# A change to a kernel

A Trainium2 kernel in Tile for eight cores. Each change is traced through the code before it is run; then its result is given, and at the end why.

## The inputs

From the reference program:

~~~python
D_MODEL = 1024
BATCH = 1
SEQ = 512
DEPTH = 1
DEC_BATCH = 1
DEC_SEQ = 1024
PAST_LEN = 128
HEAD_DIM = 64
ATTN_HEADS = 8
ATTN_WIDTH = ATTN_HEADS * HEAD_DIM
DILATION_PATTERNS = ((128, 1), (512, 4), (2048, 16))
ATTN_BLOCK = 64
ROPE_THETA = 10000.0
GLA_HEADS = 4
GLA_DK = 64
GLA_DV = 128
GLA_KW = GLA_HEADS * GLA_DK
GLA_VW = GLA_HEADS * GLA_DV
GLA_GATE_RANK = 16
GLA_TAU = 16.0
GLA_CHUNK = 64
MIX_WIDTH = ATTN_WIDTH + GLA_VW
D_FF = -(-8 * D_MODEL // (3 * 256)) * 256
EPS = 1e-6
MASK_VALUE = -1e30
SPLIT_SIZES = (ATTN_WIDTH, ATTN_WIDTH, ATTN_WIDTH, GLA_KW, GLA_KW, GLA_VW, GLA_VW, GLA_GATE_RANK, GLA_GATE_RANK)
IN_COLS = sum(SPLIT_SIZES)
kernel_name = "hybrid_dilated_attn_gla_encoder"
_drawn_inputs = setup_float32
def setup_float32(seed: int = 0) -> dict:
    key = jax.random.key(0)
    ks = jax.random.split(key, 16)
    f32 = jnp.float32
    nrm = lambda k, shape, scale: jax.random.normal(k, shape, f32) * scale
    return {
        "x_prompt": nrm(ks[0], (BATCH, SEQ, D_MODEL), 1.0),
        "x_sample": nrm(ks[1], (DEC_BATCH, DEC_SEQ, D_MODEL), 1.0),
        "norm1_g": 1.0 + nrm(ks[2], (DEPTH, D_MODEL), 0.02),
        "w_in": nrm(ks[3], (DEPTH, D_MODEL, IN_COLS), D_MODEL ** -0.5),
        "gate_up_fwd": nrm(ks[4], (DEPTH, GLA_GATE_RANK, GLA_KW), GLA_GATE_RANK ** -0.5),
        "gate_bias_fwd": nrm(ks[5], (DEPTH, GLA_KW), 0.1),
        "gate_up_bwd": nrm(ks[6], (DEPTH, GLA_GATE_RANK, GLA_KW), GLA_GATE_RANK ** -0.5),
        "gate_bias_bwd": nrm(ks[7], (DEPTH, GLA_KW), 0.1),
        "gla_norm_g": 1.0 + nrm(ks[8], (DEPTH, GLA_VW), 0.02),
        "w_out": nrm(ks[9], (DEPTH, MIX_WIDTH, D_MODEL), MIX_WIDTH ** -0.5),
        "norm2_g": 1.0 + nrm(ks[10], (DEPTH, D_MODEL), 0.02),
        "w_gate": nrm(ks[11], (DEPTH, D_MODEL, D_FF), D_MODEL ** -0.5),
        "w_up": nrm(ks[12], (DEPTH, D_MODEL, D_FF), D_MODEL ** -0.5),
        "w_down": nrm(ks[13], (DEPTH, D_FF, D_MODEL), D_FF ** -0.5),
        "final_norm_g": 1.0 + nrm(ks[14], (D_MODEL,), 0.02),
    }
def setup_float32(seed=0):
    import zlib
    import numpy as np
    out = dict(_drawn_inputs(seed))
    spreads = {}
    factors = {'norm1_g': 3.055,
     'gate_bias_fwd': 3.949,
     'gate_bias_bwd': 4.168,
     'gla_norm_g': 6.898,
     'norm2_g': 4.208,
     'final_norm_g': 2.873}
    for name, (base, spread) in spreads.items():
        noise = np.random.default_rng([zlib.crc32(name.encode()), seed]).standard_normal(out[name].shape)
        drawn = base * np.exp(spread * noise) if base else spread * noise
        out[name] = jnp.asarray(drawn.astype(out[name].dtype))
    for name, factor in factors.items():
        out[name] = (out[name] * factor).astype(out[name].dtype)
    return out
def setup_inputs():
    return {k: jnp.asarray(v).astype(jnp.bfloat16) for k, v in setup_float32(0).items()}
~~~

## The kernel

This version passes the check below. Parts that the changes do not touch are left out, as marked.

~~~python
import numpy as np
import concourse.bass as bass
from concourse import mybir
from concourse.libnrt import (TRN2_NUM_CORES_PER_NODE, PhysicalAddress, get_dma_mask_from_physical,
                              logical_to_physical_core_id)
BF = mybir.dt.bfloat16
F32 = mybir.dt.float32
AF = mybir.ActivationFunctionType
OP = mybir.AluOpType
AX = mybir.AxisListType
EPS = 1e-6
NEG = -1e30
def input_shard_spec():
    return {}
def _route(arm):
    rank = arm.logical % 8
    dst = logical_to_physical_core_id(arm.logical - rank, arm.node_id_4, trn_type="TRN2")
    assert dst // 8 == arm.pa.phys // 8
    return rank, PhysicalAddress.from_phys(dst), get_dma_mask_from_physical(arm.pa.phys, dst)
def _arrivals(arm):
    base = arm.logical - arm.logical % 8
    phys = [logical_to_physical_core_id(base + r, arm.node_id_4, trn_type="TRN2") for r in range(8)]
    return sum(bin(get_dma_mask_from_physical(p, phys[0])).count("1") for p in phys)
def _tables():
# ... lines 25 to 29 left out
    for base in (0, 64):
# ... lines 31 to 34 left out
    b1 = np.where(np.abs(w - s) <= 64, 0.0, NEG)
    b4 = np.zeros((2, 128, 256))
# ... lines 37 to 40 left out
        b4[h] = np.where(m == 0, NEG, np.log(np.maximum(m, 1)))
    b4 = b4.transpose(1, 0, 2).reshape(128, 512)
# ... lines 43 to 53 left out
    for r in range(8):
        pos = np.concatenate([64 * r + np.arange(64), 64 * (15 - r) + np.arange(64),
                              32 * r + np.arange(32), 32 * (15 - r) + np.arange(32)])
        ang = pos[None, :].astype(np.float32) * np.tile(inv, 4)[:, None]
        rope.append(np.concatenate([np.cos(ang), np.sin(ang)], 1))
    return const, tri, np.stack(rope).astype(ml_dtypes.bfloat16)
def kernel(tc, ins, outs):
# ... lines 61 to 69 left out
    grp = [list(range(8))]
    from contextlib import ExitStack
    es = ExitStack()
    with es:
        wt = es.enter_context(tc.sbuf_pool(name="wt", bufs=1))
        ps = es.enter_context(tc.psum_pool(name="ps", bufs=2))
        bp = es.enter_context(tc.sbuf_pool(name="bp", bufs=1))
        def bank(tag):
            return ps.tile([128, 512], F32, tag=tag, name=tag)
        W0, G0, X0, D0 = 0, 18432, 63488, 113664
        def at_(shape, dt, off, name):
            return wt.tile(shape, dt, offset=off, name=name)
        sendQ = at_([64, 8, 576], BF, W0, "sendQ")
        sendGV = at_([128, 8, 576], BF, W0 + 9216, "sendGV")
        wout = at_([128, 8, 1024], BF, W0, "wout")
        GW = (768, 768, 640, 640)
        goff = [0, 12288, 24576, 34816]
        gcol = [0, 768, 1536, 2176]
        wg = [at_([128, 8, GW[c]], BF, G0 + goff[c], f"wg{c}") for c in range(4)]
        wi = {}
        off = X0
        for n, wd, c0 in (("q", 512, 0), ("k", 512, 512), ("v", 512, 1024), ("vg", 512, 2048), ("og", 512, 2560),
                          ("qg", 256, 1536), ("kg", 256, 1792)):
# ... lines 93 to 97 left out
        og = at_([128, 4, 192], F32, X0 + 45056, "og")
        osq = at_([128, 4, 192], BF, X0 + 48128, "osq")
        qT = at_([65, 1536], BF, D0, "qT")
        kT = at_([65, 1536], BF, D0 + 3072, "kT")
        vaT = at_([64, 1536], BF, D0 + 6144, "vaT")
        Vn = at_([128, 12, 128], BF, D0 + 9216, "Vn")
        Vc = at_([128, 12, 128], BF, D0 + 12288, "Vc")
        recvQ = at_([64, 8, 576], BF, D0 + 15360, "recvQ")
        st = at_([128, 32, 128], BF, D0 + 15360, "st")
        recvGV = at_([128, 8, 576], BF, D0 + 24576, "recvGV")
# ... lines 108 to 112 left out
        kn = at_([128, 8, 128], BF, D0 + 33792, "kn")
        vgn = at_([128, 8, 128], BF, D0 + 35840, "vgn")
        knp = at_([64, 8, 128], BF, D0 + 37888, "knp")
        vgp = at_([64, 8, 128], BF, D0 + 39936, "vgp")
        wdn = [at_([128, 2, 1024], BF, D0 + 4096 * k, f"wdn{k}") for k in range(11)]
        csa = bp.tile([128, 256], BF, name="csa")
        csb = bp.tile([128, 896], BF, name="csb")
        ident, rot = csa[:, 0:128], csa[:, 128:256]
        b1, b4, fold = csb[:, 0:256], csb[:, 256:768], csb[:, 768:896]
        tri = bp.tile([128, 192], BF, name="tri")
        rope = bp.tile([128, 2, 192], BF, name="rope")
        gr = bp.tile([28, 128], BF, name="gr")
        gv = bp.tile([128, 28], F32, name="gv")
        g1, g2, gfin, gg = gv[:, 0:8], gv[:, 8:16], gv[:, 16:24], gv[:, 24:28]
        xo0 = bp.tile([128, 1024], BF, name="xo0")
        xo1 = bp.tile([64, 1024], BF, name="xo1")
        xnT = bp.tile([128, 8, 192], BF, name="xnT")
        smask = bp.tile([128, 4, 192], BF, name="smask")
        ones = bp.tile([128, 128], BF, name="ones")
        mhalf = bp.tile([128, 1], F32, name="mhalf")
        epst = bp.tile([128, 1], F32, name="epst")
        wr32 = bp.tile([128, 8, 32], BF, name="wr32")
        rT = bp.tile([65, 192], BF, name="rT")
        upz = bp.tile([65, 4, 128], BF, name="upz")
        sendD = bp.tile([128, 8, 4], F32, name="sendD")
        recvD = bp.tile([128, 8, 4], F32, name="recvD")
        stT = bp.tile([128, 8, 128], F32, name="stT")
        sog = bp.tile([128, 4, 192], BF, name="sog")
        recvA = bp.tile([64, 8, 192], BF, name="recvA")
        recvG = bp.tile([128, 8, 192], BF, name="recvG")
        sendA = at_([64, 8, 192], BF, D0 + 41984, "sendA")
        sendG = bp.tile([128, 8, 192], BF, name="sendG")
        rg = bp.tile([128, 4, 192], F32, name="rg")
        osg = bp.tile([128, 4, 192], BF, name="osg")
        mixG = bp.tile([128, 4, 192], BF, name="mixG")
# ... lines 148 to 154 left out
        def load_wi(n, i):
            t, c = wi[n, i]
            return nc.sync.dma_start(t[:], w_in[:, :, c:c + 256])
        def after(dma, behind):
            tc.add_manual_dep(dma.ins, behind.ins.name, mybir.DependencyInfo(mybir.DependencyClass.Sync, mybir.DependencyReason.DATA),
                              reason="load behind the exchange")
# ... lines 161 to 165 left out
        nc.gpsimd.memset(rT[64:65, :], 1.0)
# ... lines 167 to 173 left out
        nc.sync.dma_start(rope[:].rearrange("p a t -> p (a t)"), t_rope[bass.ds(pid, 1)].rearrange("o p c -> p (o c)"))
        for n, i in (("k", 0), ("k", 1), ("v", 0), ("v", 1), ("qg", 0), ("kg", 0), ("vg", 0), ("vg", 1)):
# ... lines 176 to 183 left out
        def load_gu(name, c, behind):
            dst = (wg if name == "w_gate" else wu)[c]
            src = ins[name][0].rearrange("(k p) c -> p k c", p=128)
            for k in range(0, 8, 4):
                after(nc.sync.dma_start(dst[:, k:k + 4, :], src[:, k:k + 4, gcol[c]:gcol[c] + GW[c]]), behind)
        nc.gpsimd.memset(smask[:], 1.0)
        nc.gpsimd.memset(smask[:, :, 0:128:64], 0.0)
        nc.gpsimd.memset(smask[:, :, 128:192:32], 0.0)
        nc.gpsimd.memset(kT[64:65, :], 1.0)
        nc.gpsimd.memset(Vn[:, :, 64:128], 1.0)
        nc.gpsimd.memset(Vc[:, :, 64:128], 1.0)
        nc.gpsimd.memset(sendGV[0:64, 1:8:2, 0:384], 0.0)
        nc.gpsimd.memset(sendGV[64:128, 0:8:2, 0:384], 0.0)
        nc.gpsimd.memset(sendD[:], 0.0)
        with tc.sbuf_pool(name="rot", bufs=2) as rp:
            rr = rp.tile([128, 4], F32, tag="rr", name="rr", bufs=1)
            nc.scalar.activation(junk[:], xo0[:], AF.Square, scale=1.0 / 32, accum_out=rr[:, 0:1])
            nc.vector.scalar_tensor_tensor(junk2[:], xo1[:], 1.0 / 1024, xo1[:], op0=OP.mult, op1=OP.mult, accum_out=rr[0:64, 1:2])
            dg0 = rp.tile([128, 128], BF, tag="dg0", name="dg0", bufs=1)
            dg1 = rp.tile([64, 64], BF, tag="dg1", name="dg1", bufs=1)
# ... lines 204 to 208 left out
            for i in range(8):
# ... lines 210 to 212 left out
            pg_ = ps.tile([128, 1024], BF, tag="tr", name="pg_")
# ... lines 214 to 231 left out
            def proj(n, i, tag="mm"):
                p = bank(tag)
                for e in range(2):
                    for k in range(8):
                        nc.tensor.matmul(p[:, e * 192:(e + 1) * 192], lhsT=wi[n, i][0][:, k, e * 128:(e + 1) * 128],
                                         rhs=xnT[:, k, :], start=k == 0, stop=k == 7)
                return p[:, 0:384].rearrange("p (e t) -> p e t", e=2)
# ... lines 239 to 244 left out
            for hp in range(2):
                pz = bank("s")
                for e in range(2):
                    nc.tensor.matmul(pz[:, e * 192:(e + 1) * 192], lhsT=upz[:, hp * 2 + e, :], rhs=rT[:], start=True, stop=True)
# ... lines 249 to 259 left out
            for d in range(2):
                rows = slice(64 * d, 64 * d + 64)
                nc.vector.tensor_copy(sendD[rows, d:8:2, 0:2], ep[rows, :, 63:128:64])
                nc.vector.tensor_copy(sendD[rows, d:8:2, 2:4], ep[rows, :, 159:192:32])
            for col, n in ((0, "q"), (192, "k"), (384, "v")):
                for jp in range(2):
                    pv = proj(n, jp)
                    if n != "v":
                        qc = rp.tile([128, 384], BF, tag="qc", name="qc")
                        qs = rp.tile([128, 384], BF, tag="qs", name="qs")
                        for dst, a in ((qc, 0), (qs, 1)):
                            nc.vector.tensor_tensor(dst[:].rearrange("p (e t) -> p e t", e=2), pv,
                                                    rope[:, a, :].unsqueeze(1).to_broadcast([128, 2, 192]), op=OP.mult)
                        pr = bank("tr")
# ... lines 274 to 282 left out
            with tc.collective(replica_groups=grp, shared_outs=[recvQ[:]], sems=1) as cc:
                iq = cc.remote_dma_broadcast_einops(recvQ[:], sendQ[:], remote_sem=cc.sems[0], rearrange="R p S f -> S p R f")
                cc.wait_inc(cc.sems[0], iq, acquire=[recvQ[:]])
            load_gu("w_gate", 0, cc.last_trigger)
            REV = ((slice(127, None, -1), 0, 128), (slice(191, 127, -1), 128, 64))
            for n, col, ee in (("qg", 0, ep), ("kg", 192, en)):
                pv = proj(n, 0)
                for hh in range(2):
                    src = pv[64 * hh:64 * hh + 64]
                    sc = 0.125 if n == "qg" else 1.0
                    nc.vector.scalar_tensor_tensor(sendGV[0:64, 2 * hh:8:4, col:col + 192], src, sc, ee[0:64, hh::2, :],
                                                   op0=OP.mult, op1=OP.mult)
                    for rv, o, wd in REV:
                        nc.vector.scalar_tensor_tensor(sendGV[64:128, 2 * hh + 1:8:4, col + o:col + o + wd], src[:, :, rv], sc,
                                                       ee[64:128, hh::2, o:o + wd], op0=OP.mult, op1=OP.mult)
            for jp in range(2):
                pv = proj("vg", jp)
                nc.scalar.activation(sendGV[:, 4 * jp:4 * jp + 4:2, 384:576], pv, AF.Copy)
                for rv, o, wd in REV:
                    nc.scalar.activation(sendGV[:, 4 * jp + 1:4 * jp + 4:2, 384 + o:384 + o + wd], pv[:, :, rv], AF.Copy)
            with tc.collective(replica_groups=grp, shared_outs=[recvGV[:], recvD[:]], sems=2) as cc:
                i0 = cc.remote_dma_broadcast_einops(recvD[:], sendD[:], remote_sem=cc.sems[0], rearrange="R p S f -> S p R f")
                i1 = cc.remote_dma_broadcast_einops(recvGV[:], sendGV[:], remote_sem=cc.sems[1], rearrange="R p S f -> S p R f")
                cc.wait_inc(cc.sems[0], i0, acquire=[recvD[:]])
                cc.wait_inc(cc.sems[1], i1, acquire=[recvGV[:]])
            wo_src = ins["w_out"][0].rearrange("(k p) c -> p k c", p=128)
            for k in range(0, 8, 2):
                after(nc.sync.dma_start(wout[:, k:k + 2, :], wo_src[:, k:k + 2, :]), cc.last_trigger)
            load_gu("w_up", 0, cc.last_trigger)
            load_gu("w_gate", 1, cc.last_trigger)
            for eng, dst, col in ((nc.vector, qT, 0), (nc.vector, kT, 192), (nc.gpsimd, vaT, 384)):
                for base, o, wd in ((0, 128, 32), (512, 0, 64)):
                    n = 8 * wd
                    eng.tensor_copy(dst[0:64, base:base + n].rearrange("p (r t) -> p r t", r=8), recvQ[:, :, col + o:col + o + wd])
                    eng.tensor_copy(dst[0:64, base + n:base + 2 * n].rearrange("p (r t) -> p r t", r=8),
                                    recvQ[:, ::-1, col + o + wd:col + o + 2 * wd])
            post = []
            for off, S in ((0, 512), (512, 1024)):
                p1, p2 = attention(nc, bank, rp, off, S, qT, kT, Vn, Vc, ident, b1, b4, sendA)
                post.append(p2)
                p1()
            for g in range(3):
                t0 = g * 512
                pv = ps.tile([128, 1024], BF, tag="tr", name="pv")
                for i in range(4):
                    nc.tensor.transpose(pv[:, i * 64:(i + 1) * 64], vaT[:, t0 + i * 128:t0 + (i + 1) * 128], ident[0:64, 0:64])
                for r in range(4):
                    nc.tensor.transpose(pv[:, 256 + r * 64:256 + (r + 1) * 64], vaT[:, t0 + r:t0 + 512:4], ident[0:64, 0:64])
                nc.vector.tensor_copy(Vn[:, 4 * g:4 * g + 4, 0:64], pv[:, 0:256].rearrange("p (i c) -> p i c", i=4))
                nc.vector.tensor_copy(Vc[:, 4 * g:4 * g + 4, 0:64], pv[:, 256:512].rearrange("p (i c) -> p i c", i=4))
            Q = lambda r, a, b: recvGV[:, r, a:b]
            for dst, dstp, col, eng in ((kn, knp, 192, 0), (vgn, vgp, 384, 1)):
                pk = ps.tile([128, 1024], BF, tag="tr", name="pk")
# ... lines 336 to 341 left out
                pk = ps.tile([128, 1024], BF, tag="tr", name="pk")
# ... lines 343 to 348 left out
            atp = rp.tile([64, 8, 64], BF, tag="atp", name="atp", bufs=1)
            at = rp.tile([128, 8, 128], BF, tag="at", name="at", bufs=1)
# ... lines 351 to 364 left out
            pkvs = {}
            decp = rp.tile([128, 8, 4], F32, tag="decp", name="decp", bufs=1)
            nc.vector.tensor_copy(decp[:, 1:8, 0:4:2], recvD[:, 0:7, 0:4:2])
            nc.vector.tensor_copy(decp[:, 0:7, 1:4:2], recvD[:, 1:8, 1:4:2])
            nc.vector.tensor_copy(decp[:, 7, 1:4:2], recvD[:, 7, 0:4:2])
            nc.vector.memset(decp[:, 0, 0:4:2], 0.0)
            qd = at_([128, 8, 192], BF, D0 + 6144, "qd")
            nc.gpsimd.tensor_tensor(qd[:, :, 128:192].rearrange("p r (c t) -> p r c t", c=2),
                                    recvGV[:, :, 128:192].rearrange("p r (c t) -> p r c t", c=2),
                                    decp[:, :, 2:4].unsqueeze(3).to_broadcast([128, 8, 2, 32]), op=OP.mult)
            nc.gpsimd.tensor_tensor(qd[:, :, 0:128].rearrange("p r (c t) -> p r c t", c=2),
                                    recvGV[:, :, 0:128].rearrange("p r (c t) -> p r c t", c=2),
                                    decp[:, :, 0:2].unsqueeze(3).to_broadcast([128, 8, 2, 64]), op=OP.mult)
            def state_step(seq, n):
                kk, vv, wd, dc, so = (knp, vgp, 32, 2, 0) if seq == 0 else (kn, vgn, 64, 0, 16)
                if n % 4 == 0:
                    pkvs[seq] = bank("tr")
                    for i in range(4):
                        m = n + i
                        r, par = (m, 0) if m < 8 else (15 - m, 1)
                        if m < 15:
                            nc.tensor.matmul(pkvs[seq][:, i * 128:(i + 1) * 128], lhsT=kk[par * wd:par * wd + wd, r, :],
                                             rhs=vv[par * wd:par * wd + wd, r, :], start=i == 0, stop=i == 3 or m == 14,
                                             skip_group_check=True)
                r, par = (n, 0) if n < 8 else (15 - n, 1)
                kvv = pkvs[seq][:, (n % 4) * 128:(n % 4 + 1) * 128]
                cur = stT[:, 4 * seq + n % 4, :]
                if n == 0:
                    nc.vector.tensor_copy(cur, kvv)
                else:
                    r_, p_ = (n - 1, 0) if n - 1 < 8 else (16 - n, 1)
                    nc.vector.scalar_tensor_tensor(cur, stT[:, 4 * seq + (n - 1) % 4, :], recvD[:, r_, dc + p_:dc + p_ + 1],
                                                   kvv, op0=OP.mult, op1=OP.add)
                if n % 4 == 3 or n == 14:
                    lo = n - n % 4
                    src = stT[:, 4 * seq + lo % 4:4 * seq + n % 4 + 1, :]
                    if (n // 4 + seq) % 2:
                        nc.scalar.activation(st[:, so + lo + 1:so + n + 2, :], src, AF.Copy)
                    else:
                        nc.gpsimd.tensor_copy(st[:, so + lo + 1:so + n + 2, :], src)
            for n in range(15):
                state_step(0, n)
                state_step(1, n)
            po = bank("mm")
# ... lines 409 to 411 left out
            for n in range(1, 16):
                r, par = (n, 0) if n < 8 else (15 - n, 1)
                nc.tensor.matmul(po[:, r * 64 + 32 * par:r * 64 + 32 * par + 32], lhsT=st[:, n, :],
                                 rhs=qd[:, r, 128 + 32 * par:160 + 32 * par], start=False, stop=n == 15, skip_group_check=True)
# ... lines 416 to 421 left out
            for n in range(1, 16):
# ... lines 423 to 425 left out
                nc.tensor.matmul(po[:, c:c + 64], lhsT=st[:, 16 + n, :], rhs=qd[:, r, 64 * par:64 * par + 64],
# ... lines 427 to 429 left out
            with tc.collective(replica_groups=grp, shared_outs=[recvG[:]], sems=1) as cc:
                ig = cc.remote_dma_broadcast_einops(recvG[:], sendG[:], remote_sem=cc.sems[0], rearrange="R p S f -> S p R f")
                cc.wait_inc(cc.sems[0], ig, acquire=[recvG[:]])
            for p2 in post:
                p2()
            pg2 = ps.tile([128, 1024], BF, tag="tr", name="pg2")
            nc.tensor.transpose(pg2[:, 0:28], gr[:], ident[0:28, 0:28])
            nc.vector.tensor_copy(gv[:, 8:28], pg2[:, 8:28])
            for jp in range(2):
                pv = proj("og", jp)
                sge = rp.tile([128, 384], F32, tag="row", name="sge")
                sgm = rp.tile([128, 384], F32, tag="sgm", name="sgm", bufs=1)
# ... lines 442 to 456 left out
            for name, c in (("w_up", 1), ("w_gate", 2), ("w_up", 2), ("w_gate", 3), ("w_up", 3)):
                load_gu(name, c, cc.last_trigger)
            wd_src = ins["w_down"][0].rearrange("(k p) c -> p k c", p=128)
            for k in range(11):
                after(nc.sync.dma_start(wdn[k][:], wd_src[:, 2 * k:2 * k + 2, :]), cc.last_trigger)
# ... lines 462 to 474 left out
        with tc.sbuf_pool(name="sb", bufs=1) as sb, tc.sbuf_pool(name="sr", bufs=3) as sr:
            mixA = sb.tile([128, 4, 192], BF, name="mixA")
            nc.vector.tensor_copy(mixA[0:64], recvA[:, 0:8:2, :])
            nc.vector.tensor_copy(mixA[64:128], recvA[:, 1:8:2, :])
            hT = sb.tile([128, 8, 192], BF, name="hT")
            hsq = at_([128, 8, 192], BF, X0 + 45056, "hsq")
            hg = sb.tile([128, 8, 192], BF, name="hg")
            hn = sb.tile([128, 8, 192], BF, name="hn")
# ... lines 483 to 508 left out
            r2 = sb.tile([128, 192], F32, name="r2")
            nc.scalar.activation(r2[:], pss[:, 0:192], AF.Ln, bias=epst[:], scale=1.0 / 1024)
            nc.scalar.activation(r2[:], r2[:], AF.Exp, scale=-0.5)
            dums = sb.tile([1, 1], F32, name="dums")
# ... lines 513 to 516 left out
            for m in range(22):
# ... lines 518 to 524 left out
                sg = sr.tile([128, 192], F32, tag="sg", name="sg")
                nc.scalar.activation(sg[:], p[:, 0:192], AF.Silu)
                nc.vector.tensor_tensor(act[:, m, :], sg[:], p[:, 192:384], op=OP.mult)
            gfp = sb.tile([128, 512], BF, name="gfp")
# ... lines 529 to 535 left out
            ss = sb.tile([128, 8], F32, name="ss")
            foldf = sb.tile([128, 128], F32, name="foldf")
# ... lines 538 to 577 left out
def attention(nc, bank, rp, off, S, qT, kT, Vn, Vc, ident, b1, b4, sendA):
    T = S // 128
    H = S // 512
    t0 = off // 128
    def window(i):
        lo, hi = max(0, 128 * i - 64), min(S, 128 * i + 192)
        return lo, hi, lo - (128 * i - 64)
    def scores(rows, st, mv):
        for pair in range(T // 2):
            p = bank("s")
            nc.tensor.matmul(p[:], lhsT=ident, rhs=b1.unsqueeze(1).to_broadcast([128, 2, 256]), start=True, stop=False,
                             skip_group_check=True)
            cells = []
            for e in range(2):
                i = pair * 2 + e
                lo, hi, c0 = window(i)
                nc.tensor.matmul(p[:, 256 * e + c0:256 * e + c0 + hi - lo], lhsT=st[0:rows, off + 128 * i:off + 128 * (i + 1)],
                                 rhs=mv[0:rows, off + lo:off + hi], start=False, stop=e == 1, skip_group_check=True)
                cells.append((i, 256 * e + c0, lo, hi))
            yield 0, pair, p, cells
        if H == 1:
            p = bank("s")
            nc.tensor.matmul(p[:], lhsT=ident, rhs=b4[:, 0:128].unsqueeze(1).to_broadcast([128, 4, 128]), start=True, stop=False,
                             skip_group_check=True)
            for r in range(4):
                nc.tensor.matmul(p[:, 128 * r:128 * (r + 1)], lhsT=st[0:rows, off + r:off + S:4], rhs=mv[0:rows, off + r:off + S:4],
                                 start=False, stop=r == 3, skip_group_check=True)
            yield 1, 0, p, None
        else:
            for r in range(4):
                p = bank("s")
                nc.tensor.matmul(p[:], lhsT=ident, rhs=b4, start=True, stop=False, skip_group_check=True)
                for h in range(2):
                    nc.tensor.matmul(p[:, 256 * h:256 * (h + 1)], lhsT=st[0:rows, off + 512 * h + r:off + 512 * (h + 1):4],
                                     rhs=mv[0:rows, off + r:off + S:4], start=False, stop=h == 1, skip_group_check=True)
                yield 2, r, p, None
    p1 = lambda: _pass1(nc, bank, rp, off, S, T, H, qT, kT, ident, scores)
    p2 = lambda: _pass2(nc, bank, rp, off, S, T, H, t0, qT, kT, Vn, Vc, scores, sendA)
    return p1, p2
def _pass1(nc, bank, rp, off, S, T, H, qT, kT, ident, scores):
    nm = rp.tile([128, 16], BF, tag="nm", name="nm")
# ... lines 619 to 631 left out
    for c in range(H):
# ... lines 633 to 639 left out
        row = rp.tile([65, 512], F32, tag="row", name="row")
        nc.scalar.activation(row[64:65, :], pa[64:65, :], mybir.ActivationFunctionType.Copy)
        nc.vector.tensor_tensor(qT[64:65, off + 512 * c:off + 512 * (c + 1)], row[64:65, :], pb[64:65, :], op=OP.min)
def _pass2(nc, bank, rp, off, S, T, H, t0, qT, kT, Vn, Vc, scores, sendA):
    O = [bank("o") for _ in range(H)]
    begun = [False] * H
    def pv(c, out_sl, lhsT, rhs):
        nc.tensor.matmul(O[c][:, out_sl], lhsT=lhsT, rhs=rhs, start=not begun[c], stop=False, skip_group_check=True)
        begun[c] = True
    for kind, idx, p, cells in scores(65, kT, qT):
        PT = rp.tile([128, 512], BF, tag="PT", name="PT", bufs=3)
# ... lines 651 to 664 left out
    for c in range(H):
        rs_ = rp.tile([65, 512], F32, tag="row", name="rsum")
# ... lines 667 to 680 left out
~~~

## The check

Each version is built for the chip and then run in the instruction-level simulator with its race detector on. The run must end, and the outputs must be finite and agree with the reference within bounds. A version can fail by a data race, a semaphore race, a deadlock, NaN or inf, wrong values, a read of memory that it has not written, or a refusal by the build. The simulator fills memory that was never written with NaN and refuses most reads of bytes that still belong to an earlier tile. Tile gives a tile its slot at its first write; tiles of one tag take their slots in the order in which the code first writes them, while other ready work may be reordered; a deadlock over slots is found when the kernel is built.

## Change 1, to the kernel above

~~~diff
--- before.py
+++ after.py
@@ -103,7 +103,9 @@
         Vn = at_([128, 12, 128], BF, D0 + 9216, "Vn")
         Vc = at_([128, 12, 128], BF, D0 + 12288, "Vc")
         recvQ = at_([64, 8, 576], BF, D0 + 15360, "recvQ")
-        st = at_([128, 32, 128], BF, D0 + 15360, "st")
+        st = at_([128, 16, 128], BF, G0 + 34816, "st")
+        stT = at_([128, 4, 128], F32, G0 + 38912, "stT")
+        sendG = at_([128, 8, 192], BF, G0 + 40960, "sendG")
         recvGV = at_([128, 8, 576], BF, D0 + 24576, "recvGV")
         la = at_([128, 4, 192], F32, D0 + 33792, "la")
         zm = at_([128, 4, 192], F32, D0 + 36864, "zm")
@@ -133,15 +135,13 @@
         epst = bp.tile([128, 1], F32, name="epst")
         wr32 = bp.tile([128, 8, 32], BF, name="wr32")
         rT = bp.tile([65, 192], BF, name="rT")
-        upz = bp.tile([65, 4, 128], BF, name="upz")
-        sendD = bp.tile([128, 8, 4], F32, name="sendD")
-        recvD = bp.tile([128, 8, 4], F32, name="recvD")
-        stT = bp.tile([128, 8, 128], F32, name="stT")
+        upz = bp.tile([65, 4, 192], BF, name="upz")
+        sendD = bp.tile([128, 8, 2], F32, name="sendD")
+        recvD = bp.tile([128, 8, 2], F32, name="recvD")
         sog = bp.tile([128, 4, 192], BF, name="sog")
         recvA = bp.tile([64, 8, 192], BF, name="recvA")
         recvG = bp.tile([128, 8, 192], BF, name="recvG")
         sendA = at_([64, 8, 192], BF, D0 + 41984, "sendA")
-        sendG = bp.tile([128, 8, 192], BF, name="sendG")
         rg = bp.tile([128, 4, 192], F32, name="rg")
         osg = bp.tile([128, 4, 192], BF, name="osg")
         mixG = bp.tile([128, 4, 192], BF, name="mixG")
@@ -163,7 +163,7 @@
         nc.vector.memset(epst[:], EPS)
         nc.vector.memset(upz[:], 0.0)
         nc.vector.memset(wr[:], 0.0)
-        nc.gpsimd.memset(rT[64:65, :], 1.0)
+        nc.vector.memset(rT[64:65, :], 1.0)
         nc.sync.dma_start(wr32[:], w_in[:, :, 3072:3104])
         load_wi("q", 0)
         for i, d in enumerate(("fwd", "bwd")):
@@ -171,8 +171,9 @@
                               ins["gate_up_" + d][0].rearrange("r (h k) -> r h k", h=4))
             nc.sync.dma_start(upz[64:65, :, 64 * i:64 * i + 64], ins["gate_bias_" + d][0:1].rearrange("o (h k) -> o h k", h=4))
         load_wi("q", 1)
+        nc.gpsimd.tensor_copy(upz[:, :, 128:192], upz[:, :, 0:64])
         nc.sync.dma_start(rope[:].rearrange("p a t -> p (a t)"), t_rope[bass.ds(pid, 1)].rearrange("o p c -> p (o c)"))
-        for n, i in (("k", 0), ("k", 1), ("v", 0), ("v", 1), ("qg", 0), ("kg", 0), ("vg", 0), ("vg", 1)):
+        for n, i in (("vg", 0), ("vg", 1), ("qg", 0), ("kg", 0), ("k", 0), ("k", 1), ("v", 0), ("v", 1)):
             load_wi(n, i)
         nc.sync.dma_start(csb[:], t_const[:, 256:1152])
         nc.sync.dma_start(tri[:], t_tri[bass.ds(dr, 1)].rearrange("o p c -> p (o c)"))
@@ -181,20 +182,21 @@
             nc.sync.dma_start(gr[8 * i + 8:8 * i + 8 + k, :], v.rearrange("(k p) -> k p", p=128))
         load_wi("og", 0)
         load_wi("og", 1)
-        def load_gu(name, c, behind):
+        def load_gu(name, c):
             dst = (wg if name == "w_gate" else wu)[c]
             src = ins[name][0].rearrange("(k p) c -> p k c", p=128)
             for k in range(0, 8, 4):
-                after(nc.sync.dma_start(dst[:, k:k + 4, :], src[:, k:k + 4, gcol[c]:gcol[c] + GW[c]]), behind)
-        nc.gpsimd.memset(smask[:], 1.0)
-        nc.gpsimd.memset(smask[:, :, 0:128:64], 0.0)
-        nc.gpsimd.memset(smask[:, :, 128:192:32], 0.0)
-        nc.gpsimd.memset(kT[64:65, :], 1.0)
-        nc.gpsimd.memset(Vn[:, :, 64:128], 1.0)
-        nc.gpsimd.memset(Vc[:, :, 64:128], 1.0)
-        nc.gpsimd.memset(sendGV[0:64, 1:8:2, 0:384], 0.0)
-        nc.gpsimd.memset(sendGV[64:128, 0:8:2, 0:384], 0.0)
-        nc.gpsimd.memset(sendD[:], 0.0)
+                yield nc.sync.dma_start(dst[:, k:k + 4, :], src[:, k:k + 4, gcol[c]:gcol[c] + GW[c]])
+        nc.vector.memset(kT[64:65, :], 1.0)
+        nc.vector.memset(smask[:], 1.0)
+        nc.vector.memset(smask[:, :, 0:128:64], 0.0)
+        nc.vector.memset(smask[:, :, 128:192:32], 0.0)
+        nc.vector.memset(Vn[:, :, 64:128], 1.0)
+        nc.vector.memset(Vc[:, :, 64:128], 1.0)
+        sgv = sendGV[:, :, 0:384].rearrange("p r (a t) -> p r a t", a=2)
+        for d in range(2):
+            nc.vector.memset(sgv[64 * d:64 * d + 64, 1 - d:8:2, :, 0:128], 0.0)
+            nc.vector.memset(sgv[64 * d:64 * d + 64, d:8:2, :, 128:192], 0.0)
         with tc.sbuf_pool(name="rot", bufs=2) as rp:
             rr = rp.tile([128, 4], F32, tag="rr", name="rr", bufs=1)
             nc.scalar.activation(junk[:], xo0[:], AF.Square, scale=1.0 / 32, accum_out=rr[:, 0:1])
@@ -206,7 +208,7 @@
                 nc.vector.tensor_scalar(rs, rr[0:n, i:i + 1], EPS, None, op0=OP.add)
                 nc.gpsimd.tensor_tensor(rs, rs, mhalf[0:n], op=OP.pow)
                 nc.vector.tensor_scalar(dg[:], ident[0:n, 0:n], rs, None, op0=OP.mult)
-            for i in range(8):
+            for i in range(16):
                 pw = bank("o")
                 for j in range(4):
                     nc.tensor.matmul(pw[:, j * 128:(j + 1) * 128], lhsT=ones[:], rhs=ones[:], start=j == 0, stop=j == 3, skip_group_check=True)
@@ -245,7 +247,9 @@
             for hp in range(2):
                 pz = bank("s")
                 for e in range(2):
-                    nc.tensor.matmul(pz[:, e * 192:(e + 1) * 192], lhsT=upz[:, hp * 2 + e, :], rhs=rT[:], start=True, stop=True)
+                    for u, o, wd in ((0, 0, 128), (64, 128, 64)):
+                        nc.tensor.matmul(pz[:, e * 192 + o:e * 192 + o + wd], lhsT=upz[:, hp * 2 + e, u:u + 128], rhs=rT[:, o:o + wd],
+                                         start=True, stop=True)
                 zv = pz[:, 0:384].rearrange("p (e t) -> p e t", e=2)
                 nc.scalar.activation(la[:, hp * 2:hp * 2 + 2, :], zv, AF.Abs)
                 nc.vector.tensor_scalar(zm[:, hp * 2:hp * 2 + 2, :], zv, 0.0, None, op0=OP.min)
@@ -259,18 +263,20 @@
             nc.scalar.activation(en[:], cum[:], AF.Exp, scale=1.0 / 16)
             for d in range(2):
                 rows = slice(64 * d, 64 * d + 64)
-                nc.vector.tensor_copy(sendD[rows, d:8:2, 0:2], ep[rows, :, 63:128:64])
-                nc.vector.tensor_copy(sendD[rows, d:8:2, 2:4], ep[rows, :, 159:192:32])
-            for col, n in ((0, "q"), (192, "k"), (384, "v")):
+                nc.vector.tensor_copy(sendD[rows, d:8:2, :], ep[rows, :, 63:128:64])
+                nc.vector.tensor_copy(sendD[rows, 1 - d:8:2, :], ep[rows, :, 159:192:32])
+            def attn_proj(n, col):
                 for jp in range(2):
                     pv = proj(n, jp)
                     if n != "v":
+                        qr = rp.tile([128, 384], BF, tag="qr", name="qr")
                         qc = rp.tile([128, 384], BF, tag="qc", name="qc")
                         qs = rp.tile([128, 384], BF, tag="qs", name="qs")
+                        nc.scalar.activation(qr[:].rearrange("p (e t) -> p e t", e=2), pv, AF.Copy)
                         for dst, a in ((qc, 0), (qs, 1)):
-                            nc.vector.tensor_tensor(dst[:].rearrange("p (e t) -> p e t", e=2), pv,
+                            nc.vector.tensor_tensor(dst[:].rearrange("p (e t) -> p e t", e=2), qr[:].rearrange("p (e t) -> p e t", e=2),
                                                     rope[:, a, :].unsqueeze(1).to_broadcast([128, 2, 192]), op=OP.mult)
-                        pr = bank("tr")
+                        pr = bank("o")
                         nc.tensor.matmul(pr[:, 0:384], lhsT=ident, rhs=qc[:], start=True, stop=False)
                         nc.tensor.matmul(pr[:, 0:384], lhsT=rot, rhs=qs[:], start=False, stop=True)
                         pv = pr[:, 0:384].rearrange("p (e t) -> p e t", e=2)
@@ -280,56 +286,51 @@
                             nc.vector.tensor_copy(dst, pv[64:128])
                         else:
                             nc.scalar.activation(dst, pv[64 * hh:64 * hh + 64], AF.Copy, scale=0.125 if n == "q" else 1.0)
-            with tc.collective(replica_groups=grp, shared_outs=[recvQ[:]], sems=1) as cc:
-                iq = cc.remote_dma_broadcast_einops(recvQ[:], sendQ[:], remote_sem=cc.sems[0], rearrange="R p S f -> S p R f")
-                cc.wait_inc(cc.sems[0], iq, acquire=[recvQ[:]])
-            load_gu("w_gate", 0, cc.last_trigger)
+            attn_proj("q", 0)
             REV = ((slice(127, None, -1), 0, 128), (slice(191, 127, -1), 128, 64))
+            for jp in range(2):
+                pv = proj("vg", jp)
+                nc.scalar.activation(sendGV[:, 4 * jp:4 * jp + 4:2, 384:576], pv, AF.Copy)
+                for rv, o, wd in REV:
+                    nc.scalar.activation(sendGV[:, 4 * jp + 1:4 * jp + 4:2, 384 + o:384 + o + wd], pv[:, :, rv], AF.Copy)
             for n, col, ee in (("qg", 0, ep), ("kg", 192, en)):
                 pv = proj(n, 0)
                 for hh in range(2):
                     src = pv[64 * hh:64 * hh + 64]
                     sc = 0.125 if n == "qg" else 1.0
-                    nc.vector.scalar_tensor_tensor(sendGV[0:64, 2 * hh:8:4, col:col + 192], src, sc, ee[0:64, hh::2, :],
-                                                   op0=OP.mult, op1=OP.mult)
-                    for rv, o, wd in REV:
-                        nc.vector.scalar_tensor_tensor(sendGV[64:128, 2 * hh + 1:8:4, col + o:col + o + wd], src[:, :, rv], sc,
-                                                       ee[64:128, hh::2, o:o + wd], op0=OP.mult, op1=OP.mult)
-            for jp in range(2):
-                pv = proj("vg", jp)
-                nc.scalar.activation(sendGV[:, 4 * jp:4 * jp + 4:2, 384:576], pv, AF.Copy)
-                for rv, o, wd in REV:
-                    nc.scalar.activation(sendGV[:, 4 * jp + 1:4 * jp + 4:2, 384 + o:384 + o + wd], pv[:, :, rv], AF.Copy)
+                    for half, d, tok, o, wd in ((0, 0, slice(0, 128), 0, 128), (1, 0, slice(128, 192), 128, 64),
+                                                (1, 1, REV[0][0], 0, 128), (0, 1, REV[1][0], 128, 64)):
+                        hs = slice(64 * half, 64 * half + 64)
+                        nc.vector.scalar_tensor_tensor(sendGV[hs, 2 * hh + d:8:4, col + o:col + o + wd], src[:, :, tok], sc,
+                                                       ee[hs, hh::2, o:o + wd], op0=OP.mult, op1=OP.mult)
             with tc.collective(replica_groups=grp, shared_outs=[recvGV[:], recvD[:]], sems=2) as cc:
                 i0 = cc.remote_dma_broadcast_einops(recvD[:], sendD[:], remote_sem=cc.sems[0], rearrange="R p S f -> S p R f")
                 i1 = cc.remote_dma_broadcast_einops(recvGV[:], sendGV[:], remote_sem=cc.sems[1], rearrange="R p S f -> S p R f")
                 cc.wait_inc(cc.sems[0], i0, acquire=[recvD[:]])
                 cc.wait_inc(cc.sems[1], i1, acquire=[recvGV[:]])
+            for d_ in load_gu("w_gate", 0):
+                after(d_, cc.last_trigger)
+            attn_proj("k", 192)
+            attn_proj("v", 384)
+            with tc.collective(replica_groups=grp, shared_outs=[recvQ[:]], sems=1) as cc:
+                iq = cc.remote_dma_broadcast_einops(recvQ[:], sendQ[:], remote_sem=cc.sems[0], rearrange="R p S f -> S p R f")
+                cc.wait_inc(cc.sems[0], iq, acquire=[recvQ[:]])
+            stream = list(load_gu("w_gate", 1))
+            for d_ in stream:
+                after(d_, cc.last_trigger)
             wo_src = ins["w_out"][0].rearrange("(k p) c -> p k c", p=128)
-            for k in range(0, 8, 2):
-                after(nc.sync.dma_start(wout[:, k:k + 2, :], wo_src[:, k:k + 2, :]), cc.last_trigger)
-            load_gu("w_up", 0, cc.last_trigger)
-            load_gu("w_gate", 1, cc.last_trigger)
-            for eng, dst, col in ((nc.vector, qT, 0), (nc.vector, kT, 192), (nc.gpsimd, vaT, 384)):
-                for base, o, wd in ((0, 128, 32), (512, 0, 64)):
-                    n = 8 * wd
-                    eng.tensor_copy(dst[0:64, base:base + n].rearrange("p (r t) -> p r t", r=8), recvQ[:, :, col + o:col + o + wd])
-                    eng.tensor_copy(dst[0:64, base + n:base + 2 * n].rearrange("p (r t) -> p r t", r=8),
-                                    recvQ[:, ::-1, col + o + wd:col + o + 2 * wd])
-            post = []
-            for off, S in ((0, 512), (512, 1024)):
-                p1, p2 = attention(nc, bank, rp, off, S, qT, kT, Vn, Vc, ident, b1, b4, sendA)
-                post.append(p2)
-                p1()
-            for g in range(3):
-                t0 = g * 512
-                pv = ps.tile([128, 1024], BF, tag="tr", name="pv")
-                for i in range(4):
-                    nc.tensor.transpose(pv[:, i * 64:(i + 1) * 64], vaT[:, t0 + i * 128:t0 + (i + 1) * 128], ident[0:64, 0:64])
-                for r in range(4):
-                    nc.tensor.transpose(pv[:, 256 + r * 64:256 + (r + 1) * 64], vaT[:, t0 + r:t0 + 512:4], ident[0:64, 0:64])
-                nc.vector.tensor_copy(Vn[:, 4 * g:4 * g + 4, 0:64], pv[:, 0:256].rearrange("p (i c) -> p i c", i=4))
-                nc.vector.tensor_copy(Vc[:, 4 * g:4 * g + 4, 0:64], pv[:, 256:512].rearrange("p (i c) -> p i c", i=4))
+            for k in range(0, 8, 4):
+                stream.append(nc.sync.dma_start(wout[:, k:k + 4, :], wo_src[:, k:k + 4, :]))
+                after(stream[-1], stream[-3])
+            for name, c in (("w_up", 0), ("w_up", 1), ("w_gate", 2), ("w_up", 2), ("w_gate", 3), ("w_up", 3)):
+                for d_ in load_gu(name, c):
+                    stream.append(d_)
+                    after(stream[-1], stream[-3])
+            wd_src = ins["w_down"][0].rearrange("(k p) c -> p k c", p=128)
+            for k in range(11):
+                stream.append(nc.sync.dma_start(wdn[k][:], wd_src[:, 2 * k:2 * k + 2, :]))
+            for jp in range(2):
+                nc.scalar.activation(rg[:, 2 * jp:2 * jp + 2, :], proj("og", jp), AF.Copy)
             Q = lambda r, a, b: recvGV[:, r, a:b]
             for dst, dstp, col, eng in ((kn, knp, 192, 0), (vgn, vgp, 384, 1)):
                 pk = ps.tile([128, 1024], BF, tag="tr", name="pk")
@@ -362,57 +363,32 @@
                                      start=i == 0, stop=i == 3, skip_group_check=True)
                 nc.vector.tensor_tensor(at[:, 4 * hf:4 * hf + 4, :], pa[:].rearrange("p (r c) -> p r c", r=4),
                                         tri[:, 0:128].unsqueeze(1).to_broadcast([128, 4, 128]), op=OP.mult)
-            pkvs = {}
-            decp = rp.tile([128, 8, 4], F32, tag="decp", name="decp", bufs=1)
-            nc.vector.tensor_copy(decp[:, 1:8, 0:4:2], recvD[:, 0:7, 0:4:2])
-            nc.vector.tensor_copy(decp[:, 0:7, 1:4:2], recvD[:, 1:8, 1:4:2])
-            nc.vector.tensor_copy(decp[:, 7, 1:4:2], recvD[:, 7, 0:4:2])
-            nc.vector.memset(decp[:, 0, 0:4:2], 0.0)
-            qd = at_([128, 8, 192], BF, D0 + 6144, "qd")
-            nc.gpsimd.tensor_tensor(qd[:, :, 128:192].rearrange("p r (c t) -> p r c t", c=2),
-                                    recvGV[:, :, 128:192].rearrange("p r (c t) -> p r c t", c=2),
-                                    decp[:, :, 2:4].unsqueeze(3).to_broadcast([128, 8, 2, 32]), op=OP.mult)
-            nc.gpsimd.tensor_tensor(qd[:, :, 0:128].rearrange("p r (c t) -> p r c t", c=2),
-                                    recvGV[:, :, 0:128].rearrange("p r (c t) -> p r c t", c=2),
-                                    decp[:, :, 0:2].unsqueeze(3).to_broadcast([128, 8, 2, 64]), op=OP.mult)
-            def state_step(seq, n):
-                kk, vv, wd, dc, so = (knp, vgp, 32, 2, 0) if seq == 0 else (kn, vgn, 64, 0, 16)
+            place = lambda n: (n, 0) if n < 8 else (15 - n, 1)
+            for n in range(15):
                 if n % 4 == 0:
-                    pkvs[seq] = bank("tr")
-                    for i in range(4):
-                        m = n + i
-                        r, par = (m, 0) if m < 8 else (15 - m, 1)
-                        if m < 15:
-                            nc.tensor.matmul(pkvs[seq][:, i * 128:(i + 1) * 128], lhsT=kk[par * wd:par * wd + wd, r, :],
-                                             rhs=vv[par * wd:par * wd + wd, r, :], start=i == 0, stop=i == 3 or m == 14,
-                                             skip_group_check=True)
-                r, par = (n, 0) if n < 8 else (15 - n, 1)
-                kvv = pkvs[seq][:, (n % 4) * 128:(n % 4 + 1) * 128]
-                cur = stT[:, 4 * seq + n % 4, :]
+                    pkv = bank("tr")
+                    for i in range(min(4, 15 - n)):
+                        r, par = place(n + i)
+                        for kk, vv, wd in ((kn, vgn, 64), (knp, vgp, 32)):
+                            nc.tensor.matmul(pkv[:, i * 128:(i + 1) * 128], lhsT=kk[par * wd:par * wd + wd, r, :],
+                                             rhs=vv[par * wd:par * wd + wd, r, :], start=i == 0 and wd == 64,
+                                             stop=(i == 3 or n + i == 14) and wd == 32, skip_group_check=True)
+                cur, kvv = stT[:, n % 4, :], pkv[:, (n % 4) * 128:(n % 4 + 1) * 128]
                 if n == 0:
                     nc.vector.tensor_copy(cur, kvv)
                 else:
-                    r_, p_ = (n - 1, 0) if n - 1 < 8 else (16 - n, 1)
-                    nc.vector.scalar_tensor_tensor(cur, stT[:, 4 * seq + (n - 1) % 4, :], recvD[:, r_, dc + p_:dc + p_ + 1],
-                                                   kvv, op0=OP.mult, op1=OP.add)
-                if n % 4 == 3 or n == 14:
-                    lo = n - n % 4
-                    src = stT[:, 4 * seq + lo % 4:4 * seq + n % 4 + 1, :]
-                    if (n // 4 + seq) % 2:
-                        nc.scalar.activation(st[:, so + lo + 1:so + n + 2, :], src, AF.Copy)
-                    else:
-                        nc.gpsimd.tensor_copy(st[:, so + lo + 1:so + n + 2, :], src)
-            for n in range(15):
-                state_step(0, n)
-                state_step(1, n)
-            po = bank("mm")
+                    r, par = place(n - 1)
+                    nc.vector.scalar_tensor_tensor(cur, stT[:, (n - 1) % 4, :], recvD[:, r, par:par + 1], kvv, op0=OP.mult, op1=OP.add)
+                r, par = place(n)
+                nc.gpsimd.tensor_scalar(st[:, n + 1, :], cur, recvD[:, r, par:par + 1], None, op0=OP.mult)
+            po = bank("tr")
             for r in range(8):
                 nc.tensor.matmul(po[:, r * 64:(r + 1) * 64], lhsT=vgp[:, r, :], rhs=atp[:, r, :],
                                  start=r == 0, stop=False, skip_group_check=True)
             for n in range(1, 16):
                 r, par = (n, 0) if n < 8 else (15 - n, 1)
                 nc.tensor.matmul(po[:, r * 64 + 32 * par:r * 64 + 32 * par + 32], lhsT=st[:, n, :],
-                                 rhs=qd[:, r, 128 + 32 * par:160 + 32 * par], start=False, stop=n == 15, skip_group_check=True)
+                                 rhs=Q(r, 128 + 32 * par, 160 + 32 * par), start=False, stop=n == 15, skip_group_check=True)
             nc.scalar.activation(sendG[:, :, 128:192], po[:].rearrange("p (r t) -> p r t", r=8), AF.Copy)
             poa, pob = bank("mm"), bank("mm")
             for r in range(8):
@@ -423,20 +399,40 @@
                 r, par = (n, 0) if n < 8 else (15 - n, 1)
                 po = poa if r < 4 else pob
                 c = (r % 4) * 128 + 64 * par
-                nc.tensor.matmul(po[:, c:c + 64], lhsT=st[:, 16 + n, :], rhs=qd[:, r, 64 * par:64 * par + 64],
+                nc.tensor.matmul(po[:, c:c + 64], lhsT=st[:, n, :], rhs=Q(r, 64 * par, 64 * par + 64),
                                  start=False, stop=n in (11, 15), skip_group_check=True)
             for hf, po in ((1, pob), (0, poa)):
                 nc.scalar.activation(sendG[:, 4 * hf:4 * hf + 4, 0:128], po[:].rearrange("p (r t) -> p r t", r=4), AF.Copy)
             with tc.collective(replica_groups=grp, shared_outs=[recvG[:]], sems=1) as cc:
                 ig = cc.remote_dma_broadcast_einops(recvG[:], sendG[:], remote_sem=cc.sems[0], rearrange="R p S f -> S p R f")
                 cc.wait_inc(cc.sems[0], ig, acquire=[recvG[:]])
+            for eng, dst, col in ((nc.vector, qT, 0), (nc.scalar, kT, 192), (nc.scalar, vaT, 384)):
+                for base, o, wd in ((0, 128, 32), (512, 0, 64)):
+                    n = 8 * wd
+                    cp = eng.tensor_copy if eng is nc.vector else (lambda a, b: nc.scalar.activation(a, b, AF.Copy))
+                    cp(dst[0:64, base:base + n].rearrange("p (r t) -> p r t", r=8), recvQ[:, :, col + o:col + o + wd])
+                    cp(dst[0:64, base + n:base + 2 * n].rearrange("p (r t) -> p r t", r=8), recvQ[:, ::-1, col + o + wd:col + o + 2 * wd])
+            post = []
+            for off, S in ((0, 512), (512, 1024)):
+                p1, p2 = attention(nc, bank, rp, off, S, qT, kT, Vn, Vc, ident, b1, b4, sendA)
+                post.append(p2)
+                p1()
+            for g in range(3):
+                t0 = g * 512
+                pv = ps.tile([128, 1024], BF, tag="tr", name="pv")
+                for i in range(4):
+                    nc.tensor.transpose(pv[:, i * 64:(i + 1) * 64], vaT[:, t0 + i * 128:t0 + (i + 1) * 128], ident[0:64, 0:64])
+                for r in range(4):
+                    nc.tensor.transpose(pv[:, 256 + r * 64:256 + (r + 1) * 64], vaT[:, t0 + r:t0 + 512:4], ident[0:64, 0:64])
+                nc.scalar.activation(Vn[:, 4 * g:4 * g + 4, 0:64], pv[:, 0:256].rearrange("p (i c) -> p i c", i=4), AF.Copy)
+                nc.scalar.activation(Vc[:, 4 * g:4 * g + 4, 0:64], pv[:, 256:512].rearrange("p (i c) -> p i c", i=4), AF.Copy)
             for p2 in post:
                 p2()
             pg2 = ps.tile([128, 1024], BF, tag="tr", name="pg2")
             nc.tensor.transpose(pg2[:, 0:28], gr[:], ident[0:28, 0:28])
             nc.vector.tensor_copy(gv[:, 8:28], pg2[:, 8:28])
             for jp in range(2):
-                pv = proj("og", jp)
+                pv = rg[:, 2 * jp:2 * jp + 2, :]
                 sge = rp.tile([128, 384], F32, tag="row", name="sge")
                 sgm = rp.tile([128, 384], F32, tag="sgm", name="sgm", bufs=1)
                 sgev, sgmv = (t[:].rearrange("p (e t) -> p e t", e=2) for t in (sge, sgm))
@@ -454,11 +450,6 @@
             with tc.collective(replica_groups=grp, shared_outs=[recvA[:]], sems=1) as cc:
                 ia = cc.remote_dma_broadcast_einops(recvA[:], sendA[:], remote_sem=cc.sems[0], rearrange="R p S f -> S p R f")
                 cc.wait_inc(cc.sems[0], ia, acquire=[recvA[:]])
-            for name, c in (("w_up", 1), ("w_gate", 2), ("w_up", 2), ("w_gate", 3), ("w_up", 3)):
-                load_gu(name, c, cc.last_trigger)
-            wd_src = ins["w_down"][0].rearrange("(k p) c -> p k c", p=128)
-            for k in range(11):
-                after(nc.sync.dma_start(wdn[k][:], wd_src[:, 2 * k:2 * k + 2, :]), cc.last_trigger)
             for jp in range(2):
                 js = slice(jp * 2, jp * 2 + 2)
                 nc.vector.tensor_tensor(og[:, js, 0:128], recvG[:, 4 * jp:4 * jp + 4:2, 0:128], recvG[:, 4 * jp + 1:4 * jp + 4:2, 127::-1], op=OP.add)
~~~

### Trace

1. The diff, hunk by hunk.
 - `st` shrinks to 16 slots. `st`, `stT` and `sendG` move to G0+34816, G0+38912 and G0+40960.
 - `upz` widens to 192 columns; `sendD` and `recvD` narrow to [128, 8, 2].
 - Several gpsimd memsets go to vector; `upz[:, :, 128:192]` is copied from columns 0:64; the `wi` load order changes.
 - `load_gu` becomes a generator; the zeroing of `sendGV` is rearranged.
 - The warm-up loop runs 16 times; the gate matmul is split 128/64; `sendD` is packed.
 - `attn_proj` gains a `qr` tile, and `pr` moves to tag "o".
 - The GLA exchange comes before the Q exchange.
 - `stream` issues wg1, wout, wu0, wu1, wg2, wu2, wg3, wu3 and all of `wdn` early. The og projection goes to `rg`.
 - The state loop fuses both sequences into one `pkv`; `qd` and `decp` disappear.
 - The qT/kT/vaT copies, pass 1 and the V transposes move below the recvG exchange. The late weight loads are removed.

2. Packing. `sgv` zeroes, for d=0, rows 0:64 of odd destinations at tokens 0:128 and of even ones at 128:192; for d=1 the complements in rows 64:128. The four writes are (half 0, d 0, 0:128), (1, 0, 128:192), (1, 1, reversed 0:128) and (0, 1, reversed 128:192). Together they cover every cell once. For the short tokens `upz[..., 64:192]` is bwd then fwd, so rows 0:64 carry bwd, which matches odd destinations. `sendD[rows, 1 - d:8:2, :]` follows the same swap and fills all 8 destinations, so losing its memset leaves no unwritten cell.

3. State arithmetic. Formerly `decp` scaled q of chunk n by the decay of chunk n-1. Now `st[:, n + 1]` is `cur` times the decay at `place(n)`, and chunk n reads `st[:, n]`.
 - n=0 writes st[1]; n=7 uses (7,0) and writes st[8]; n=14 uses (1,1) and writes st[15]. Reads are 1..15, so st[0] is not needed.
 - The recurrence at n=8 reads `recvD[:, 7, 0]`, as before.
 - kn and knp have zeros in opposite halves of the key columns, so their sum keeps the sequences apart. The GpSimd operands `stT`, `recvD` and `st` are all in SBUF, which that engine can reach.

4. PSUM in `pkv`. Only the first matmul of a bank has `start`; later column groups find clear bits and overwrite, then the wd=32 matmul accumulates. For n=0 both operands begin at partition 0. For m=8 kn uses rows 64:128 and knp rows 32:64, into the same columns. The Trainium skill's PSUM page warns that different row tiles must not write one bank at once, and its measured errors are for row tiles of one tiling mode. These are a 64-row and a 32-row tile, so the page does not settle this pair. A possible bank conflict remains open.

5. Generators and indices. `list(load_gu("w_gate", 1))` gives 2 entries; after the first wout append the length is 3, so `stream[-3]` is legal. Each paced load follows the one two earlier. The other `load_gu` generators are consumed by for loops. The wdn loop appends without any `after`, so no pacing edge holds those loads.

6. Space. `bp` loses 4096 bytes of `stT` and 3072 of `sendG`; `upz` gains 512; `rp` gains two `qr` slots of 768 and loses `decp`. The total falls.

7. Shared bytes at G0. wg3 is `goff` 34816 with 8*640*2 = 10240 bytes, so G0+34816..45056. `st` covers 34816..38912, `stT` ..40960 and `sendG` ..44032, all inside wg3. Which is written first? In the code, `("w_gate", 3)` in the stream precedes `nc.vector.tensor_copy(cur, kvv)`, the first write of `stT`. The readers of wg3 are in the FFN, after everything that uses `sendG`. In code order wg3 therefore takes the bytes first and frees them only after the FFN. Yet the FFN needs recvG, hence `sendG` and `st`.

 Could the scheduler put `st` first? The wg3 load is paced behind about twelve half-loads, and the wu loads wait for `wi` readers. Those readers, the og projection included, need only `xnT` and weights, never `st`. Nothing printed makes wg3 wait for the state loop; only timing could. If `stT` won, `st` and `sendG` would then hold the range in overlap. This place alone is schedule-dependent.

8. Shared bytes at D0. The wdn tiles are 4096 bytes each from D0.
 - wdn0, 0..4096, overlaps qT and kT. `kT[64:65, :]` was memset early, so wdn0 must wait for kT's last reader. qT can be written meanwhile. wdn1 also waits on kT.
 - wdn2 and wdn3 wait on Vn and Vc, which were memset early.
 - wdn4 and wdn5 wait on recvQ; wdn6..8 wait on recvGV, whose end is 33792, past the start of wdn8 at 32768.
 - wdn9 is 36864..40960. It overlaps zm (36864..39936), vgn (35840..37888), knp (37888..39936) and vgp (39936..41984). What else lies there, from lines 110 to 112, is left out.

9. Is wdn9 held back until vgn, knp and vgp have lived? zm is a gate temporary, and any gate temporary there has its last use at or before the `sendGV` products. No early memset holds vgn, knp or vgp: their first write is in the `for dst, dstp, col, eng` loop, printed below the stream. That loop reads `recvGV`, so it waits for the exchange, whereas wdn9 reads DRAM and for its bytes waits only for the temporaries, without an `after`. It is both earlier in the code and ready earlier.

10. Follow that choice. wdn9 owns 36864..40960 until the down projection. vgn, knp and vgp cannot get their bytes. The state matmuls need them, `sendG` needs the states, recvG needs `sendG`, the mix needs recvG, and the down projection needs the mix. The cycle is closed. In the kernel before the change the wdn loads stood below the recvA exchange, after all users of these bytes; moving them removed the `after(..., cc.last_trigger)` that kept them there.

11. wdn10, 40960..45056, meets vgp and `sendA` in the same manner: `sendA` is first written in pass 2, far below.

12. Weighing. The arithmetic and packing close. The `pkv` row-tile pair is a possible runtime conflict. The slot cycle arises through wdn9 and wdn10, with wg3 as a further candidate, and it would be met at build, before any run. It would be avoided only if the scheduler emitted those loads after the GLA buffers despite their earlier place and readiness. The forecast is a deadlock over slots.

Verdict before the run: it deadlocks (chance of passing: 19 in 100).

### Result

The version deadlocked.

~~~text
concourse.bass_interp.DeadlockException: Deadlock detected!
Tile s_924 (needed by I-925, InstMatmult from kernel.py::591) is waiting for a slot of tag 's' (without tag= or offset=, a tile's tag is its name) of pool 'ps' (bufs=2); all of that tag's slots are held by s_912, s_918.
Tile wdn0_155 (needed by I-668, InstDMACopy from kernel.py::331) is waiting for a slot of tag 'offset=113664 bytes=4096 bufs=1 align_bytes=32' of pool 'wt' (bufs=1); live tiles on the bytes of that tag's free slots: kT_137.
Tile wdn1_156 (needed by I-669, InstDMACopy from kernel.py::331) is waiting for a slot of tag 'offset=117760 bytes=4096 bufs=1 align_bytes=32' of pool 'wt' (bufs=1); live tiles on the bytes of that tag's free slots: kT_137.
Tile wdn2_157 (needed by I-670, InstDMACopy from kernel.py::331) is waiting for a slot of tag 'offset=121856 bytes=4096 bufs=1 align_bytes=32' of pool 'wt' (bufs=1); live tiles on the bytes of that tag's free slots: Vn_139.
Tile wdn6_161 (needed by I-674, InstDMACopy from kernel.py::331) is waiting for a slot of tag 'offset=138240 bytes=4096 bufs=1 align_bytes=32' of pool 'wt' (bufs=1); live tiles on the bytes of that tag's free slots: recvGV_145.
Tile wdn7_162 (needed by I-675, InstDMACopy from kernel.py::331) is waiting for a slot of tag 'offset=142336 bytes=4096 bufs=1 align_bytes=32' of pool 'wt' (bufs=1); live tiles on the bytes of that tag's free slots: recvGV_145.
Tile wdn8_163 (needed by I-676, InstDMACopy from kernel.py::331) is waiting for a slot of tag 'offset=146432 bytes=4096 bufs=1 align_bytes=32' of pool 'wt' (bufs=1); live tiles on the bytes of that tag's free slots: recvGV_145.
Tile knp_153 (needed by I-724, InstTensorCopy from kernel.py::342) is waiting for a slot of tag 'offset=151552 bytes=2048 bufs=1 align_bytes=32' of pool 'wt' (bufs=1); live tiles on the bytes of that tag's free slots: wdn9_164.
[cut]
~~~

## Trying a fix

Steps 9 and 10 found it: `knp_153` at 151552 waits for `wdn9_164`. Step 7's `wg3` likewise precedes `stT`; `wdn0` and `wdn1` precede `qT` and `vaT`. The printed message is cut. First writes at shared offsets keep code order, so these loads belong below the exchanges.

~~~diff
--- before.py
+++ after.py
@@ -323,11 +323,9 @@
                 stream.append(nc.sync.dma_start(wout[:, k:k + 4, :], wo_src[:, k:k + 4, :]))
                 after(stream[-1], stream[-3])
-            for name, c in (("w_up", 0), ("w_up", 1), ("w_gate", 2), ("w_up", 2), ("w_gate", 3), ("w_up", 3)):
+            for name, c in (("w_up", 0), ("w_up", 1), ("w_gate", 2), ("w_up", 2), ("w_up", 3)):
                 for d_ in load_gu(name, c):
                     stream.append(d_)
                     after(stream[-1], stream[-3])
             wd_src = ins["w_down"][0].rearrange("(k p) c -> p k c", p=128)
-            for k in range(11):
-                stream.append(nc.sync.dma_start(wdn[k][:], wd_src[:, 2 * k:2 * k + 2, :]))
             for jp in range(2):
                 nc.scalar.activation(rg[:, 2 * jp:2 * jp + 2, :], proj("og", jp), AF.Copy)
@@ -407,4 +405,7 @@
                 ig = cc.remote_dma_broadcast_einops(recvG[:], sendG[:], remote_sem=cc.sems[0], rearrange="R p S f -> S p R f")
                 cc.wait_inc(cc.sems[0], ig, acquire=[recvG[:]])
+            for d_ in load_gu("w_gate", 3):
+                stream.append(d_)
+                after(stream[-1], stream[-3])
             for eng, dst, col in ((nc.vector, qT, 0), (nc.scalar, kT, 192), (nc.scalar, vaT, 384)):
                 for base, o, wd in ((0, 128, 32), (512, 0, 64)):
@@ -451,4 +452,6 @@
                 ia = cc.remote_dma_broadcast_einops(recvA[:], sendA[:], remote_sem=cc.sems[0], rearrange="R p S f -> S p R f")
                 cc.wait_inc(cc.sems[0], ia, acquire=[recvA[:]])
+            for k in range(11):
+                stream.append(nc.sync.dma_start(wdn[k][:], wd_src[:, 2 * k:2 * k + 2, :]))
             for jp in range(2):
                 js = slice(jp * 2, jp * 2 + 2)
~~~

`st`, `stT` and `sendG` are now first written before `wg3`, and every printed user of the `wdn` bytes before `wdn`, so each load waits only for work that does not need it. No byte is added, and the list still has an entry at `stream[-3]`. The remaining risks are the 64-row and 32-row matmuls sharing `pkv`, first run now, and offsets in left-out lines. The packing and decay arithmetic close, so a pass is likely. Chance of passing: 82 in 100.

The patched version passed the check.

The pass confirms that the slot cycle is gone and that no second fault shows in the check; the patched version was not run on a chip. The patch cures the fault by the order of first writes: for `wdn` it restores the old order, and for `w_gate` 3 it puts the load after the tiles that change 1 placed on its bytes. It gives up the early place of `wdn` and of the `w_gate` 3 load, but keeps the rest of the stream. Both groups moved together, so the run does not show that each move is needed.

## Why change 1 failed

The rule that decides the case is the settled one on tiles placed by offset: where they overlap, Tile keeps the first writes in program order, and each waits for the last use of the tiles written earlier on its bytes. A load written early therefore holds its bytes until its last reader, although it reads only DRAM. Before the change the `wdn` loads stood below the recvA exchange, after the first writes of the printed tiles that share their bytes. `wg3` shared its bytes with no printed tile; the change moved `st`, `stT` and `sendG` onto them.

On a chip. The build stops while the instructions are being ordered, so no program exists and nothing reaches a chip.

The trace in hindsight. The verdict was right. Steps 9 and 10 decided it and hold. The sentence of step 8 that qT can be written meanwhile does not: qT shares D0 to D0+3072 with wdn0, is first written later in the code, and so waits for wdn0's last use. That is a second cycle, which needs no FFN reader: wdn0 waits for kT, as the message shows, the last readers of kT are in the attention passes, these need qT, and qT stands behind wdn0. The doubt of step 7 is settled by the same rule: `st`, `stT` and `sendG` come after wg3 in the code, so timing cannot put them first. The escape that step 12 leaves, that the scheduler might emit the early loads after the GLA buffers, is ruled out in the same way. Step 10 credits the `after` for the old order; the patched version passes without one on wdn, so the place in the code is enough. Step 9 rests partly on tiles in left-out lines. The `pkv` pair of step 4 stays in the patched version, and a simulator pass settles nothing about the chip.

To carry over. When a load is moved earlier into a tile at a fixed offset, list every tile whose bytes overlap it and check that none first written later in the code is needed for the load tile's own last use, or for the last use of an earlier tile that the load waits for.
